# A change to a kernel

A Trainium2 kernel in raw Bass. Each change is traced through the code before it is run; then its result is given, and at the end why.

## The inputs

From the reference program:

~~~python
D_MODEL = 1024
BATCH = 1
SEQ = 512
DEPTH = 2
HEAD_DIM = 64
FOX_HEADS = (3 * D_MODEL) // (8 * HEAD_DIM)
FOX_WIDTH = FOX_HEADS * HEAD_DIM
DIFF_QK_DIM = 32
DIFF_V_DIM = 2 * DIFF_QK_DIM
DIFF_HEADS = D_MODEL // (4 * DIFF_V_DIM)
DIFF_WIDTH = DIFF_HEADS * DIFF_V_DIM
SGU_HEAD_DIM = 64
SGU_WIDTH = D_MODEL - FOX_WIDTH - DIFF_WIDTH
SGU_HEADS = SGU_WIDTH // SGU_HEAD_DIM
CHUNK = 128
Q_BLOCK = 128
IN_COLS = 3 * FOX_WIDTH + FOX_HEADS + 3 * DIFF_WIDTH + 2 * SGU_WIDTH
D_FF = 2816
ALPHA = (2 * DEPTH) ** 0.25
BETA = (8 * DEPTH) ** -0.25
LN_EPS = 1e-5
NEG_INF = -1e30
kernel_name = 'hybrid_fox_diff_sgu_macaron_deepnorm'
_drawn_inputs = setup_inputs
def setup_inputs(seed: int = 0) -> dict:
    key = jax.random.key(seed)
    ks = jax.random.split(key, 32)
    L, D, F = DEPTH, D_MODEL, D_FF
    def nrm(k, shape, scale):
        return jax.random.normal(k, shape, jnp.float32) * scale
    def gain(k, shape):
        return 1.0 + nrm(k, shape, 0.02)
    return {
        'x': nrm(ks[0], (BATCH, SEQ, D), 1.0),
        'ffn_a_w_gate': nrm(ks[1], (L, D, F), D ** -0.5),
        'ffn_a_w_up': nrm(ks[2], (L, D, F), D ** -0.5),
        'ffn_a_w_down': nrm(ks[3], (L, F, D), BETA * F ** -0.5),
        'norm_a_g': gain(ks[4], (L, D)),
        'norm_a_b': nrm(ks[5], (L, D), 0.02),
        'w_in': nrm(ks[6], (L, D, IN_COLS), D ** -0.5),
        'fox_f_bias': jax.random.uniform(ks[7], (L, FOX_HEADS), jnp.float32, 1.0, 4.0),
        'diff_lambda_q1': nrm(ks[8], (L, DIFF_QK_DIM), 0.1),
        'diff_lambda_k1': nrm(ks[9], (L, DIFF_QK_DIM), 0.1),
        'diff_lambda_q2': nrm(ks[10], (L, DIFF_QK_DIM), 0.1),
        'diff_lambda_k2': nrm(ks[11], (L, DIFF_QK_DIM), 0.1),
        'diff_norm_g': gain(ks[12], (L, DIFF_WIDTH)),
        'sgu_norm_g': gain(ks[13], (L, SGU_WIDTH)),
        'sgu_norm_b': nrm(ks[14], (L, SGU_WIDTH), 0.02),
        'sgu_w_s': nrm(ks[15], (L, SGU_HEADS, CHUNK, CHUNK), CHUNK ** -0.5),
        'sgu_b_s': 1.0 + nrm(ks[16], (L, SGU_HEADS, CHUNK), 0.1),
        'w_out': nrm(ks[17], (L, D, D), BETA * D ** -0.5),
        'norm_m_g': gain(ks[18], (L, D)),
        'norm_m_b': nrm(ks[19], (L, D), 0.02),
        'ffn_b_w_gate': nrm(ks[20], (L, D, F), D ** -0.5),
        'ffn_b_w_up': nrm(ks[21], (L, D, F), D ** -0.5),
        'ffn_b_w_down': nrm(ks[22], (L, F, D), BETA * F ** -0.5),
        'norm_b_g': gain(ks[23], (L, D)),
        'norm_b_b': nrm(ks[24], (L, D), 0.02),
    }
def setup_inputs(seed=0):
    import zlib
    import numpy as np
    out = dict(_drawn_inputs(seed))
    spreads = {}
    factors = {'diff_lambda_q1': 2.923,
     'diff_lambda_k1': 7.174,
     'diff_lambda_q2': 3.924,
     'diff_lambda_k2': 3.282,
     'diff_norm_g': 22.378,
     'sgu_norm_g': 32.903,
     'sgu_norm_b': 33.629,
     'sgu_b_s': 2.892}
    for name, (base, spread) in spreads.items():
        noise = np.random.default_rng([zlib.crc32(name.encode()), seed]).standard_normal(out[name].shape)
        drawn = base * np.exp(spread * noise) if base else spread * noise
        out[name] = __import__('jax').numpy.asarray(drawn.astype(out[name].dtype))
    for name, factor in factors.items():
        out[name] = (out[name] * factor).astype(out[name].dtype)
    return out
~~~

## The kernel

This version passes the check below. Parts that the changes do not touch are left out, as marked.

~~~python
from contextlib import ExitStack
import math
import numpy as np
import concourse.bass as bass
from concourse import mybir
ALU = mybir.AluOpType
ACT = mybir.ActivationFunctionType
F32 = mybir.dt.float32
F32R = mybir.dt.float32r
AX = mybir.AxisListType
P = 128
L = 2
D = 1024
S = 512
F = 2816
NT = S // P
NC = D // P
NPAIR = F // P // 2
HD = 64
FOX_H, DIFF_H, SGU_H = 6, 4, 6
FOX_W, DIFF_W, SGU_W = FOX_H * HD, DIFF_H * HD, SGU_H * HD
# ... lines 22 to 36 left out
F_AT = SGU_W
V_PARTS = [(SGU_W + FOX_H, 0, 122), (SGU_W, 122, 128), (0, 250, 390)]
KHALF = NC // 2
NAT_HALF = 256
SLOT = 2 * D
BODIES = FOX_P + DIFF_P
# ... lines 43 to 50 left out
STEPS = 2 * NT
# ... lines 52 to 55 left out
NAT_BANK = [0, 0, 4]
DIFF_AT = [1, 3]
PAIRS = [FOX_P + DIFF_AT.index(b) if b in DIFF_AT else b // 2 for b in range(BODIES)]
ALL = BODIES * STEPS
# ... lines 60 to 68 left out
HALF = S // 2
SEVEN = [("A11", "B11"), ("S3", "T3"), ("S1", "T1"), ("S2", "T2"), ("A12", "B21"), ("A22", "T4"), ("S4", "B22")]
# ... lines 71 to 74 left out
AHEAD = 1
HELD = 1
HALF_BANKS = [(2, 3, 4, 5), (6, 7, 4, 5)]
def build(nc, x_in, a_w, b_w, d_w, gb_row, gb_col, mix_row, mix_col, ws_in, lamv, out):
    ctx = ExitStack()
    with ctx:
        def sb(name, shape, dt=F32):
            return ctx.enter_context(nc.sbuf_tensor(name, shape, dt))
        def sem(name):
            return ctx.enter_context(nc.semaphore(name))
        stacks = nc.dram_tensor("stacks", [BODIES, 2, STACK, 4, S], F32, kind="Internal").ap()
        psum = ctx.enter_context(nc.psum_tensor("psum", [P, 8, 512], F32))
        bank = [psum[:, i, :] for i in range(8)]
# ... lines 88 to 90 left out
        xhi = sb("xhi", [P, NC, S], F32R)
        xlo = sb("xlo", [P, NC, S], F32R)
# ... lines 93 to 100 stand in the diff
        mixc = sb("mixc", [P, SGU_H])
        ident = sb("ident", [P, P])
# ... lines 103 to 113 left out
        brow = sb("brow", [P, S], F32R)
# ... lines 115 to 125 left out
        flog = sb("flog", [P, NT, FOX_H])
        fneg = sb("fneg", [P, NT, FOX_H])
        fexp = sb("fexp", [P, NT, FOX_H])
# ... lines 129 to 135 stand in the diff
        lamp = sb("lamp", [P, L, 2, 2, 32])
        lams = sb("lams", [P, L, 2])
# ... lines 138 to 177 left out
        thi_ok = sem("thi_ok")
        tlo_ok = sem("tlo_ok")
# ... lines 180 to 193 left out
        ve_ok = sem("ve_ok")
# ... lines 195 to 201 stand in the diff
        fneg_ok = sem("fneg_ok")
# ... lines 203 to 205 left out
        cum_done = sem("cum_done")
# ... lines 207 to 214 stand in the diff
        grs_ok = sem("grs_ok")
# ... lines 216 to 223 stand in the diff
        qhi_ok = sem("qhi_ok")
# ... lines 225 to 228 left out
        rows_put = sem("rows_put")
# ... lines 230 to 244 left out
        rinv_ok = sem("rinv_ok")
# ... lines 246 to 255 stand in the diff
        dve_ok = sem("dve_ok")
# ... lines 257 to 266 left out
        fin_pool = sem("fin_pool")
# ... lines 268 to 286 stand in the diff
        h32 = {"A": s32[:, 2, :], "B": s32[:, 3, :]}
# ... lines 288 to 295 stand in the diff
        stack = [w_[:, :].rearrange("p (t n) -> p t n", t=4) for w_ in (whi["D"], wlo["D"])]
        diff_g = mixr[:, 0:DIFF_W]
        sgu_g = mixr[:, DIFF_W:DIFF_W + SGU_W]
        sgu_b = mixr[:, DIFF_W + SGU_W:DIFF_W + 2 * SGU_W]
        f_bias = mixr[:, DIFF_W + 2 * SGU_W:]
        Y_DIFF, Y_SGU = FOX_W, FOX_W + DIFF_W
# ... lines 302 to 305 left out
        def count(l, G, m):
            if m == 0:
                return l * ALL + G + 1
# ... lines 309 to 311 left out
        def _(sp):
# ... lines 313 to 339 left out
            sp.dma_start(nat[:, 0:2, :], x_in[:, 0:2, :]).then_inc(x_landed, 16)
# ... lines 341 to 344 left out
            for l in range(L):
                fill("B", l * B_ALL)
                fill("D", l * D_ALL)
                if l == 0:
                    sp.wait_ge(pos_ok, 1 + DIFF_H)
# ... lines 350 to 356 stand in the diff
                                    sp.dma_start(stacks[b, h, STACK - 1:STACK, 2 + m, :],
                                                 brow[32 * i:32 * i + 1, :].bitcast(F32)).then_inc(rows_put, 16)
# ... lines 359 to 361 left out
                sp.wait_ge(tlo_ok, (2 * l + 1) * SEVENS)
# ... lines 363 to 367 left out
                sp.dma_start(wsr, ws_in[bass.ds(l, 1), :, :].rearrange("a p n -> (a p) n")).then_inc(ws_landed, 16)
# ... lines 369 to 373 left out
                def put_query(b):
                    hi, lo = stage(b)[0:2]
                    sp.wait_ge(qk_ok, (l * BODIES + b) * 2 + 1)
                    put(b, 0, (hi, hi, lo), q_put)
                def put_key(b):
                    hi, lo = stage(b)[2:4]
# ... lines 380 to 406 left out
            for n, t in enumerate((1, 2, 3, 0)):
# ... lines 408 to 411 left out
                sp.dma_start(out[:, t, :], nat[:, t, :]).then_inc(out_done, 16)
            sp.wait_ge(out_done, 16 * NT)
        @block.gpsimd
        def _(pool):
            g = nc.gpsimd
            n = 0
            def done(ins):
                nonlocal n
                n += 1
                ins.then_inc(const_ok, 1)
# ... lines 422 to 425 left out
            done(g.memset(mask, 0.0))
            done(g.memset(since[:, :], 1.0))
            for h in range(DIFF_H):
                done(g.memset(slopes[:, h:h + 1], -SLOPES[h]))
            done(g.memset(half[:, :], -0.5))
# ... lines 431 to 437 stand in the diff
            for l in range(L):
                done(g.memset(olam[:, l:l + 1], 1.0 - LAM_INIT[l]))
                done(g.memset(ilam[:, l:l + 1], LAM_INIT[l]))
            for p in range(BODIES):
                done(g.memset(qscale[:, p:p + 1], (HD // 2) ** -0.5 if p in DIFF_AT else HD ** -0.5))
            pool.wait_ge(const_ok, n)
            done(g.affine_select(out=mask, in_=mask, compare_op=ALU.is_ge, fill=NEG, base=0,
                                 pattern=[[-1, P]], channel_multiplier=1))
            done(g.affine_select(out=since[:, :], in_=since[:, :], compare_op=ALU.is_ge, fill=0.0, base=-3 * P,
                                 pattern=[[1, 7 * P]], channel_multiplier=-1))
            pool.wait_ge(const_ok, n)
            g.iota(pos, pattern=[[1, S]], base=0, channel_multiplier=0,
# ... lines 450 to 452 left out
            for h in range(DIFF_H):
                pool.wait_ge(pos_ok, 1 + h)
                g.tensor_tensor(brow[32 * h:32 * h + 1, :], pos, slopes[64:65, h:h + 1].broadcast_to([1, S]),
                                ALU.mult).then_inc(pos_ok, 1)
# ... lines 457 to 459 left out
            def scale_gain(q):
                pool.wait_ge(gbr_landed, 16 * q + 16)
                for w in range(2):
                    g.tensor_tensor(gbr[:, w, :], gbr[:, w, :], alpha[:, :].broadcast_to([P, D]), ALU.mult).then_inc(rs_step, 1)
            def residual(l, j):
# ... lines 465 to 470 left out
                def gain(t):
                    g.tensor_tensor(res[:, t, :], nat[:, t, :], gbr[:, 0, :], ALU.mult).then_inc(rs_step, 1)
                def bias(t, k):
                    pool.wait_ge(rs_step, s0 + 2 + k)
                    g.tensor_tensor(res[:, t, :], res[:, t, :], gbr[:, 1, :], ALU.add).then_inc(res_ok, 1)
# ... lines 476 to 489 left out
            def root(v, out_, in_, step, k, ready, n_):
                g.tensor_tensor(v, in_, eps[:, :].broadcast_to([P, n_]), ALU.add).then_inc(step, 1)
# ... lines 492 to 506 left out
            for l in range(L):
# ... lines 508 to 552 left out
                for h, lo_done in enumerate((None, lo_ok["B"])):
                    pool.wait_ge(hi_ok["B"], l * B_ALL + B_WO + 1)
                    c = slice(h * D, h * D + D)
                    ins = g.tensor_tensor(wlo["B"][:, c], raw["B"][:, c], whi["B"][:, c].bitcast(F32), ALU.subtract)
# ... lines 557 to 574 left out
                g.tensor_tensor(wlo["A"][:, :], raw["A"][:, :], whi["A"][:, :].bitcast(F32),
                                ALU.subtract).then_inc(lo_ok["A"], 1)
# ... lines 577 to 588 left out
        def _(act):
# ... lines 590 to 618 left out
            def ffn(l, f):
                turn_z(3 * l + 2 * f, l * B_ALL + f * B_FFN2, l * Y_ALL + f * Y_FFN2)
                def pair(i, last):
# ... lines 622 to 632 left out
                    a.activation(hhi["A"], h32["A"], ACT.Copy).then_inc(hhi_ok["A"], 1)
# ... lines 634 to 637 left out
                    for h in range(2):
                        act.wait_ge(h32_ok["B"], it * 2 + h + 1 + AHEAD)
                        a.activation(hhi["B"][:, h * 256:h * 256 + 256], h32["B"][:, h * 256:h * 256 + 256],
                                     ACT.Copy).then_inc(hhi_ok["B"], 1)
                    if not last:
                        split("B", l * B_ALL + f * B_FFN2 + i + 1)
                def seven(j):
# ... lines 645 to 651 left out
                    a.activation(hi7[:, A_AT["A11"], :], h32["A"][:, 0:HALF], ACT.Copy).then_inc(a1_hi, 1)
                    act.wait_ge(s3_ok, n + 1)
                    a.activation(hi7[:, A_AT["S3"], :], sums[:, S_AT["S3"], :], ACT.Copy).then_inc(a1_hi, 1)
# ... lines 655 to 661 stand in the diff
                                     ACT.Silu).then_inc(silu_ok["B"], 1)
                    act.wait_ge(h32_ok["B"], it * 2 + 2 + AHEAD)
                    a.activation(hi7[:, A_AT["A12"]:A_AT["A22"] + 1, :],
                                 h32["B"].rearrange("p (a n) -> p a n", a=2), ACT.Copy).then_inc(a2_hi, 1)
                    act.wait_ge(s12_ok, 2 * n + 2)
                    a.activation(hi7[:, A_AT["S1"]:A_AT["S2"] + 1, :],
                                 sums[:, S_AT["S1"]:S_AT["S2"] + 1, :], ACT.Copy).then_inc(s12_hi, 1)
                    act.wait_ge(s4_ok, n + 1)
                    a.activation(hi7[:, A_AT["S4"], :], sums[:, S_AT["S4"], :], ACT.Copy).then_inc(s4_hi, 1)
# ... lines 671 to 679 left out
            for l in range(L):
                ffn(l, 0)
                turn_z(3 * l + 1, l * B_ALL + B_NAT, l * Y_ALL + Y_WO)
                def query(b):
# ... lines 684 to 686 left out
                    a.activation(stage(b)[0], bank[6][:, :], ACT.Copy, scale=qscale[:, b:b + 1]).then_inc(qhi_ok, 1)
                def key(b):
# ... lines 689 to 691 left out
                    a.activation(stage(b)[2], bank[7][:, :], ACT.Copy).then_inc(khi_ok, 1)
# ... lines 693 to 702 left out
                for j in range(NPROJ):
                    lo, at, n_ = V_PARTS[j]
# ... lines 705 to 714 left out
                    if j == 0:
                        act.wait_ge(rows_put, 16 * 18)
                        act.wait_ge(rs_step, (3 * l + 1) * 7 + 2 + NT)
                    for t in range(NT):
                        src = bank[t + NAT_BANK[j]]
                        if j == 0:
# ... lines 721 to 730 stand in the diff
                        split("A", l * A_ALL + A_NATS[1])
                        key(0)
                        act.wait_ge(fneg_ok, l + 1)
# ... lines 734 to 741 stand in the diff
                    for m in range(2 if is_diff(G) else 1):
                        act.wait_ge(max_ok[m], count(l, G, m))
                        if G >= 2:
                            act.wait_ge(pt_done, l * ALL + G - 1)
                        w = (G % NT + 1) * P
# ... lines 747 to 757 stand in the diff
                    b = 6 + i % 2 if i < len(EARLY) else 1 + 2 * (i % 2)
                    a.activation(xhi[:, c, :], bank[b][:, :], ACT.Copy).then_inc(ythi_ok, 1)
                def wo_half(s, n, h):
                    act.wait_ge(landed[s], n * 16 + 16)
                    c = slice(h * D, h * D + D)
                    ins = a.activation(whi[s][:, c], raw[s][:, c], ACT.Copy)
# ... lines 764 to 767 left out
                act.wait_ge(sgu_done, (l + 1) * (SGU_H // 2))
                act.wait_ge(gbr_landed, 16 * (3 * l + 2) + 16)
                for w in range(2):
                    a.activation(gbr[:, w, :], gbr[:, w, :], ACT.Copy, scale=ALPHA).then_inc(rs_step, 1)
                query(1)
                query_half(2)
                for G in range(ALL):
# ... lines 775 to 781 stand in the diff
                    if k == NT and b < EARLY_BODY:
# ... lines 783 to 787 left out
                    if b == BODIES - 1:
                        if k in LATE_TURNS:
                            y_hi(LATE_TURNS[k])
# ... lines 791 to 797 stand in the diff
                y_hi(NC - 1)
# ... lines 799 to 803 left out
        def _(pe):
            t_ = nc.tensor
            def product(out_, pairs, start=True, stop=True, check=False):
                n = 3 * len(pairs)
                k = 0
                for (shi, slo), (mhi, mlo) in pairs:
                    for a_, b_ in ((shi, mhi), (shi, mlo), (slo, mhi)):
                        k += 1
                        ins = t_.matmul(out_, a_, b_, start=(start and k == 1), stop=(stop and k == n), skip_group_check=check)
                return ins
# ... lines 814 to 817 left out
            def turn_z(q, h, y):
                for t in range(2):
# ... lines 820 to 825 left out
                    for i in range(NT):
# ... lines 827 to 831 left out
                        for c in (2 * i, 2 * i + 1):
                            lo = (c % 2) * HALF + t * P
# ... lines 834 to 878 left out
            def seventh(n, d, k):
                a_, b_ = SEVEN[k]
# ... lines 881 to 916 left out
            def late_weights(l, n):
                pe.wait_ge(yt_ok, l * NC + len(EARLY) + n + 1)
                ready, at = [(dw_ok, l + 1), (lo_ok["D"], l * D_ALL + D_WO + 1 + AHEAD),
# ... lines 920 to 928 left out
            def ffn(l, f):
                def gate_up(s, i, halved=False, between=None):
# ... lines 931 to 933 left out
                    def chunk(h, c):
                        lo, n_ = (0, S) if h is None else (h * HALF, HALF)
# ... lines 936 to 1023 left out
            def heads(l):
                def scores(G):
                    b, k = divmod(G, STEPS)
                    hh, t = divmod(k, NT)
                    n_ = (t + 1) * P
# ... lines 1029 to 1032 left out
                    for m in range(maps):
# ... lines 1034 to 1036 left out
                        for n in (range(2) if maps == 1 else (m,)):
                            t_.matmul(bank[i][:, 0:n_], tile[0:STACK, n, t * P:t * P + P], tile[0:STACK, 2 + n, 0:n_],
                                      start=(n == 0 or maps == 2), stop=False)
                        t_.matmul(bank[i][:, t * P:n_], identr[:, :], maskr[:, :], start=False, stop=True).then_inc(s_done[m], 1)
                def turn_p(G):
# ... lines 1042 to 1045 left out
                    pe.wait_ge(o_ok, l * ALL + max(G - 1, 0) + AHEAD)
                    for e in range(G % NT + 1):
                        ins = t_.transpose(bank[4 + G % 2][:, e * P:e * P + P], s32[:, 2 * (G % 2), e * P:e * P + P], ident[:, :])
                    ins.then_inc(pt_done, 1)
# ... lines 1050 to 1063 stand in the diff
                    if k == 0 and b <= EARLY_BODY:
                        between = early(l) if b == EARLY_BODY else project(l, b + 2)
                    scores(G)
                    next(between, None)
                    if G >= 2:
                        values(G - 2)
# ... lines 1070 to 1075 left out
                values(ALL - 2)
                early_output(l, 6, 3)
                turn_p(ALL - 1)
# ... lines 1079 to 1102 left out
            for l in range(L):
                ffn(l, 0)
                def natural(j, halved=False):
                    n_a, n_b = l * A_ALL + A_NATS[j], l * B_ALL + B_NAT + j
                    def half_group(s, h, c):
                        lo = 0 if s == "A" else NAT_HALF
                        for t in range(NT) if h is None else (2 * h, 2 * h + 1):
                            ins = product(bank[t][:, lo:lo + NAT_HALF], [(x(c, t * P, P), w(s, c * NAT_HALF, NAT_HALF))],
                                          start=(c == 0), stop=(c == NC - 1))
                        return ins
                    def chunk(i, c):
                        s = "A" if c < KHALF else "B"
                        for t in range(NT):
                            ins = product(bank[t + NAT_BANK[j]][:, 0:NAT_N[j]],
                                          [(x(c, t * P, P), w(s, c % KHALF * 512, NAT_N[j]))],
# ... lines 1118 to 1123 stand in the diff
                        pe.wait_ge(lo_ok["B"], n_b + 1 + AHEAD)
                        for c in range(NC):
# ... lines 1126 to 1128 left out
                    if j == 2:
                        pe.wait_ge(nat_free["B"], l * NT + AHEAD)
# ... lines 1131 to 1144 left out
                def cumulate():
                    pe.wait_ge(lf_ok, l + 1)
                    for b in range(NT):
                        ins = t_.matmul(bank[4][0:FOX_H, :], lf[:, b, :], since[:, (3 - b) * P:(3 - b) * P + S],
# ... lines 1149 to 1151 left out
                for _ in project(l, 0):
                    pass
# ... lines 1154 to 1165 stand in the diff
                for _ in project(l, 1):
                    pass
                pe.wait_ge(sgu_out, l * SGU_H + SGU_H)
# ... lines 1169 to 1172 left out
        def _(dve):
            v = nc.vector
            def f32(ap):
                return ap.bitcast(F32)
            def split(s, n):
                dve.wait_ge(hi_ok[s], n + 1)
                v.tensor_tensor(wlo[s][:, :], raw[s][:, :], f32(whi[s][:, :]), ALU.subtract).then_inc(lo_ok[s], 1)
            def half_chunk(q, h, c):
# ... lines 1181 to 1185 left out
                if c >= 1:
                    dve.wait_ge(xhi_ok, n)
                    v.tensor_tensor(xlo[:, c - 1, t], x32[c - 1], f32(xhi[:, c - 1, t]), ALU.subtract).then_inc(x_ok, 1)
            def turn(q, b_fill, begun):
                for h in range(2):
                    for c in range(begun if h == 0 else 0, NC + 1):
                        half_chunk(q, h, c)
                        if h == 0 and c == (5 if begun else 4):
# ... lines 1194 to 1196 left out
                            v.tensor_scalar(nat[:, last, :], res[:, last, :], mv[:, last, 0:1], rstd[:, last:last + 1],
                                            ALU.subtract, ALU.mult).then_inc(zd_ok, 1)
                    if h == 0:
                        split("B", b_fill)
            def accumulate(o, b, scale, step):
                t, hf = divmod(o, 2)
                r = res[:, t, hf * 512:hf * 512 + 512]
                v.scalar_tensor_tensor(out=r, in0=bank[b][:, :], scalar=scale, in1=r,
                                       op0=ALU.mult, op1=ALU.add).then_inc(step, 1)
            def add(y, o, scale):
# ... lines 1207 to 1249 left out
            def ffn(l, f):
# ... lines 1251 to 1256 left out
                    v.tensor_tensor(h32["A"], silu["A"], bank[1][:, :], ALU.mult).then_inc(h32_ok["A"], 1)
                    split("A", l * A_ALL + f * A_FFN2 + i + 1)
                    dve.wait_ge(hhi_ok["A"], n + 1 + AHEAD)
                    v.tensor_tensor(hlo["A"], h32["A"], f32(hhi["A"]), ALU.subtract).then_inc(h_ok["A"], 1)
# ... lines 1261 to 1270 left out
                def weight_sums(n, d, k):
# ... lines 1272 to 1277 left out
                    else:
                        dve.wait_ge(t_ok, 4 * n + 2)
                        v.tensor_tensor(t2, b22, b12, ALU.subtract).then_inc(t_ok, 1)
                        dve.wait_ge(t_ok, 4 * n + 3)
                        v.tensor_tensor(t4, t2, b21, ALU.subtract).then_inc(t_ok, 1)
                def gather(n, k):
# ... lines 1284 to 1286 left out
                    v.scalar_tensor_tensor(out=to, in0=psum[:, 4 + k % 2 * 2:6 + k % 2 * 2, :], scalar=0.5 * sign, in1=to,
                                           op0=ALU.mult, op1=ALU.add).then_inc(m_free, 1)
                def fold(k):
# ... lines 1290 to 1293 left out
                    def add_to(y, x, after=None):
                        if after is not None:
                            dve.wait_ge(fold_ok, q * 8 + after)
                        v.tensor_tensor(y, y, x, ALU.add).then_inc(fold_ok, 1)
# ... lines 1298 to 1313 left out
                def seven(j, more=True):
# ... lines 1315 to 1320 left out
                    def low(k, raw_, n_=1):
                        c = slice(A_AT[k], A_AT[k] + n_)
                        return v.tensor_tensor(lo7[:, c, :], raw_, f32(hi7[:, c, :]), ALU.subtract)
                    dve.wait_ge(silu_ok["A"], it + 1)
                    v.tensor_tensor(h32["A"], silu["A"], bank[1][:, :], ALU.mult).then_inc(h32_ok["A"], 1)
                    dve.wait_ge(h32_ok["A"], it + 1 + AHEAD)
                    v.tensor_tensor(s3, a11, a21, ALU.subtract).then_inc(s3_ok, 1)
                    split("A", l * A_ALL + f * A_FFN2 + i + 1)
                    dve.wait_ge(a1_hi, 2 * n + 2)
                    low("A11", a11.rearrange("p (a n) -> p a n", a=1))
# ... lines 1331 to 1337 stand in the diff
                        v.tensor_tensor(h32["B"][:, t], silu["B"][:, t], bank[3][:, t], ALU.mult).then_inc(h32_ok["B"], 1)
                    dve.wait_ge(h32_ok["B"], it * 2 + 2 + AHEAD)
                    v.tensor_tensor(s1, a21, a22, ALU.add).then_inc(s12_ok, 1)
                    dve.wait_ge(s12_ok, 2 * n + 1)
                    v.tensor_tensor(s2, s1, a11, ALU.subtract).then_inc(s12_ok, 1)
                    dve.wait_ge(s12_ok, 2 * n + 2)
                    v.tensor_tensor(s4, a12, s2, ALU.subtract).then_inc(s4_ok, 1)
# ... lines 1345 to 1364 left out
                        fold(3)
# ... lines 1366 to 1373 stand in the diff
                with dve.Fori(0, SEVENS - 1) as j:
# ... lines 1375 to 1384 left out
            counted_ahead = [y_ok, lo_ok["A"], lo_ok["B"], lo_ok["D"], y_done, h32_ok["A"], h32_ok["B"], hhi_ok["A"],
                             hhi_ok["B"], nat_free["A"], nat_free["B"], pv_done, o_ok, m_free]
# ... lines 1387 to 1389 left out
            v.tensor_tensor(lamp[:, :, :, 0, :], lamp[:, :, :, 0, :], lamp[:, :, :, 1, :], ALU.mult).then_inc(lam_step, 1)
            dve.wait_ge(lam_step, 1)
            v.tensor_reduce(lams[:, :, :], lamp[:, :, :, 0, :], AX.X, ALU.add).then_inc(lam_step, 1)
            dve.wait_ge(lame_ok, 1)
            v.tensor_tensor(nlam[:, :], lame[:, :, 1], lame[:, :, 0], ALU.subtract).then_inc(lam_step, 1)
            dve.wait_ge(lam_step, 3)
            dve.wait_ge(const_ok, CONSTS)
            v.tensor_tensor(nlam[:, :], nlam[:, :], ilam[:, :], ALU.subtract).then_inc(lam_step, 1)
# ... lines 1398 to 1402 left out
            for l in range(L):
# ... lines 1404 to 1407 left out
                v.tensor_scalar(diff_g, diff_g, olam[:, bass.ds(l, 1)], None, ALU.mult).then_inc(dgs_ok, 1)
                split("A", l * A_ALL + A_QKS[0])
                split("B", l * B_ALL + B_NAT + 1)
                def query(b):
                    dve.wait_ge(qhi_ok, l * BODIES + b + 1)
                    v.scalar_tensor_tensor(out=stage(b)[1], in0=bank[6][:, :], scalar=qscale[:, b:b + 1],
                                           in1=f32(stage(b)[0]), op0=ALU.mult, op1=ALU.subtract).then_inc(qk_ok, 1)
# ... lines 1415 to 1430 stand in the diff
                dve.wait_ge(gate_ok, l * NT + NT)
                for t in range(NT):
                    v.bn_stats(gst[:, t, :], nat[:, t, 0:SGU_W]).then_inc(gst_ok, 1)
                query(0)
                dve.wait_ge(gst_ok, l * NT + NT)
# ... lines 1436 to 1443 stand in the diff
                v.scalar_tensor_tensor(out=lf[:, :, :], in0=flog[:, :, :], scalar=0.0, in1=fln[:, :, :],
                                       op0=ALU.min, op1=ALU.subtract).then_inc(lf_ok, 1)
                dve.wait_ge(grs_ok, l + 1)
                for t in range(NT):
                    v.tensor_scalar(nat[:, t, 0:SGU_W], nat[:, t, 0:SGU_W], gmv[:, t, 0:1], grs[:, t:t + 1],
                                    ALU.subtract, ALU.mult).then_inc(gn_ok, 1)
                for t in range(NT):
                    dve.wait_ge(gn_ok, l * NT + t + 1)
                    v.tensor_tensor(nat[:, t, 0:SGU_W], nat[:, t, 0:SGU_W], sgu_g, ALU.mult).then_inc(gg_ok, 1)
# ... lines 1453 to 1467 stand in the diff
                    o = bank[1 + h // 2][:, (h % 2) * 256:(h % 2) * 256 + 256].rearrange("p (c n) -> p c n", c=NT)
                    u = nat[:, :, Y_SGU + h * HD:Y_SGU + h * HD + HD]
                    v.scalar_tensor_tensor(out=u, in0=o, scalar=mixc[:, h:h + 1], in1=u, op0=ALU.add,
                                           op1=ALU.mult).then_inc(sgu_out, 1)
                def y_lo(i):
# ... lines 1473 to 1475 left out
                    v.tensor_tensor(xlo[:, c, :], bank[b][:, :], f32(xhi[:, c, :]), ALU.subtract).then_inc(yt_ok, 1)
# ... lines 1477 to 1481 left out
                def rms(p, stage):
                    pair = l * DIFF_P + p
                    lo = Y_DIFF + p * 2 * HD
                    yd = nat[:, :, lo:lo + 2 * HD]
                    if stage == 0:
                        dve.wait_ge(o_ok, l * ALL + (DIFF_AT[p] + 1) * STEPS + AHEAD)
                        v.scalar_tensor_tensor(out=sq[:, :, :], in0=yd, scalar=1.0 / HD, in1=yd, op0=ALU.mult,
                                               op1=ALU.mult).then_inc(sq_ok, 1)
                    elif stage == 1:
                        dve.wait_ge(sq_ok, pair + 1)
                        v.tensor_reduce(dms[:, p * STEPS:p * STEPS + STEPS], sq[:, :, :].rearrange("p t (h n) -> p (t h) n", n=HD),
                                        AX.X, ALU.add).then_inc(dms_ok, 1)
                    elif stage == 2:
                        dve.wait_ge(drs_ok, pair + 1)
                        for t in range(NT):
                            yt = yd[:, t, :].rearrange("p (h n) -> p h n", n=HD)
                            i = p * STEPS + 2 * t
                            v.tensor_tensor(yt, yt, drs[:, i:i + 2].broadcast_to([P, 2, HD]), ALU.mult).then_inc(dn_ok, 1)
                    else:
                        dve.wait_ge(dgs_ok, l + 1)
                        for t in range(NT):
                            dve.wait_ge(dn_ok, pair * NT + t + 1)
                            ins = v.tensor_tensor(yd[:, t, :], yd[:, t, :], diff_g[:, p * 2 * HD:(p + 1) * 2 * HD], ALU.mult)
                        ins.then_inc(y_ok, 1)
                def row_max(G):
                    w_ = (G % NT + 1) * P
# ... lines 1508 to 1512 left out
                def inverse(G):
                    dve.wait_ge(exp_ok[0], count(l, G, 0))
                    i = 2 * (G % 2)
                    v.reciprocal(rinv[:, G % STEPS, 0:1], rsum[:, i:i + 1]).then_inc(rinv_ok, 1)
                def mix(G):
# ... lines 1518 to 1521 left out
                    v.reciprocal(rinv[:, j, :], rsum[:, i:i + 2]).then_inc(rinv_ok, 1)
                    dve.wait_ge(rinv_ok, l * ALL + G + 1)
                    v.tensor_scalar(wlam[:, j:j + 1], rinv[:, j, 1:2], rsum[:, i:i + 1], nlam1[:, :],
                                    ALU.mult, ALU.mult).then_inc(wlam_ok, 1)
                    dve.wait_ge(wlam_ok, count(l, G, 1))
# ... lines 1527 to 1537 stand in the diff
                    dve.wait_ge(pv_done, l * ALL + G + 1 + AHEAD)
                    c = PAIRS[b] * 2 * HD + hh * HD
# ... lines 1540 to 1549 stand in the diff
                for G in range(ALL):
                    b, k = divmod(G, STEPS)
# ... lines 1552 to 1556 left out
                        inverse(G - 1)
                    if G >= 2:
# ... lines 1559 to 1566 stand in the diff
                        query(b + 2)
# ... lines 1568 to 1572 left out
                    if b in RMS_AT and k in RMS_AT[b]:
                        rms(DIFF_AT.index(b - 1), RMS_AT[b].index(k))
# ... lines 1575 to 1581 stand in the diff
                dve.wait_ge(wo_free, l * 8 + 8)
                last_outputs(l, 1, l * Y_ALL + Y_WO, 1.0)
                ffn(l, 1)
            dve.wait_ge(gbr_landed, 16 * 3 * L + 16)
            for n, t in enumerate((1, 2, 3)):
# ... lines 1587 to 1589 left out
                v.scalar_tensor_tensor(out=nat[:, t, :], in0=res[:, t, :], scalar=mv[:, t, 0:1], in1=gbr[:, 0, :],
                                       op0=ALU.subtract, op1=ALU.mult).then_inc(fin_step, 1)
                dve.wait_ge(fin_step, n + 1)
                v.scalar_tensor_tensor(out=nat[:, t, :], in0=nat[:, t, :], scalar=rstd[:, t:t + 1], in1=gbr[:, 1, :],
                                       op0=ALU.mult, op1=ALU.add).then_inc(fin_ok, 1)
# ... lines 1595 to 1605 left out
    A, B, Dn = [], [], []
# ... lines 1607 to 1624 left out
    A, B, Dn = np.concatenate(A + [A[0][0:1]]), np.concatenate(B), np.concatenate(Dn)
# ... lines 1626 to 1654 left out
~~~

## The check

Each version is built for the chip and then run in the instruction-level simulator with its race detector on. The run must end, and the outputs must be finite and agree with the reference within bounds. A version can fail by a data race, a semaphore race, a deadlock, NaN or inf, wrong values, a read of memory that it has not written, or a refusal by the build. The simulator fills memory that was never written with NaN and refuses most reads of bytes that still belong to an earlier tile. The race detector takes semaphore waits and drains, with what follows from them, as order. Queue order serves between TensorE's matmuls and transposes, except in the row-tile case below; on another engine it does not order a compute instruction's write after an earlier compute instruction's read, whatever the distance. It also counts as data races, when nothing orders them, two engines on one PSUM bank and 32-partition quadrant, reads included; two matmuls from different row tiles of one tiling mode into one bank and quadrant; and two Pool instructions in which different Q7 cores both read or both write the same 16 partitions, the cores being counted from each operand's start partition. A wait on an engine's compute instruction covers its earlier compute instructions. Most reads of SBUF or PSUM bytes last written under another tensor's name are refused, padding included.

## Change 1, to the kernel above

~~~diff
--- before.py
+++ after.py
@@ -93,8 +93,9 @@
         res = sb("res", [P, NT, D])
         nat = sb("nat", [P, NT, D])
         s32 = sb("s32", [P, 4, 512])
-        hl = sb("hl", [P, 9, 512], F32R)
-        vals = sb("vals", [P, NT, 2, FOX_W + DIFF_W], F32R)
+        hl = sb("hl", [P, 10, 512], F32R)
+        vals = sb("vals", [P, NT, FOX_W + DIFF_W])
+        thi = sb("thi", [P, 3 * 512], F32R)
         gbr = sb("gbr", [P, 2, D])
         gbc = sb("gbc", [P, 2, NC])
         mix = sb("mix", [P, MIX + NT * 2 * HD])
@@ -129,7 +130,6 @@
         fln = sb("fln", [P, NT, FOX_H])
         lf = sb("lf", [P, NT, FOX_H])
         negm = sb("negm", [P, 4])
-        olo = sb("olo", [P, 2, HD])
         rsum = sb("rsum", [P, 4])
         rinv = sb("rinv", [P, STEPS, 2])
         wlam = sb("wlam", [P, STEPS])
@@ -195,7 +195,6 @@
         rstd_ok = sem("rstd_ok")
         nmr_step = sem("nmr_step")
         nmr_ok = sem("nmr_ok")
-        vhi_ok = sem("vhi_ok")
         nat_free = {s: sem(f"nat_free_{s}") for s in "AB"}
         gate_ok = sem("gate_ok")
         f_ok = sem("f_ok")
@@ -207,8 +206,6 @@
         chi_ok = sem("chi_ok")
         c_ok = sem("c_ok")
         ws_tri = sem("ws_tri")
-        wshi_ok = sem("wshi_ok")
-        wslo_ok = sem("wslo_ok")
         gst_ok = sem("gst_ok")
         gmv_ok = sem("gmv_ok")
         gve_ok = sem("gve_ok")
@@ -216,8 +213,6 @@
         gn_ok = sem("gn_ok")
         gg_ok = sem("gg_ok")
         gb_ok = sem("gb_ok")
-        ghi_ok = sem("ghi_ok")
-        glo_ok = sem("glo_ok")
         sgu_done = sem("sgu_done")
         sgu_out = sem("sgu_out")
         q_done = sem("q_done")
@@ -246,10 +241,8 @@
         wlam_ok = sem("wlam_ok")
         mixp_ok = sem("mixp_ok")
         pt_done = sem("pt_done")
-        pthi_ok = sem("pthi_ok")
-        pt_ok = sem("pt_ok")
+        p_ok = sem("p_ok")
         pv_done = sem("pv_done")
-        olo_ok = sem("olo_ok")
         o_ok = sem("o_ok")
         sq_ok = sem("sq_ok")
         dms_ok = sem("dms_ok")
@@ -268,19 +261,13 @@
         out_done = sem("out_done")
         wsr = s32[:, 0:2, :].rearrange("p a n -> p (a n)")[:, 0:SGU_H * P]
         hlf = hl[:, :, :].rearrange("p a n -> p (a n)")
-        ghi = hlf[:, 0:NT * SGU_W].rearrange("p (t n) -> p t n", t=NT)
-        glo = hlf[:, NT * SGU_W:2 * NT * SGU_W].rearrange("p (t n) -> p t n", t=NT)
-        wshi = hlf[:, 2 * NT * SGU_W:2 * NT * SGU_W + SGU_H * P]
-        wslo = hlf[:, 2 * NT * SGU_W + SGU_H * P:2 * NT * SGU_W + 2 * SGU_H * P]
         x32 = [s32[:, c // 2, (c % 2) * HALF:(c % 2) * HALF + HALF] for c in range(NC)]
-        vhi, vlo = vals[:, :, 0, :], vals[:, :, 1, :]
         mixr = mix[:, 0:MIX]
         sq = mix[:, MIX:].rearrange("p (t n) -> p t n", t=NT)
         hi7 = hlf[:, 0:7 * HALF].rearrange("p (a n) -> p a n", a=7)
         lo7 = hlf[:, 7 * HALF:14 * HALF].rearrange("p (a n) -> p a n", a=7)
         sums = s32[:, 0:2, :].rearrange("p a (b n) -> p (a b) n", b=2)
-        valf = vals[:, :, :, :].rearrange("p t a n -> p (t a n)")
-        thi, tlo = valf[:, 0:3 * 512], valf[:, 3 * 512:6 * 512]
+        tlo = hlf[:, 7 * 512:10 * 512]
         tsum = mix[:, 0:3 * 512]
         sum_q = {k: nat[:, i, :].rearrange("p (a n) -> p a n", a=2) for i, k in enumerate((0, 2, 3, 1))}
         silu = {"A": s32[:, 0, :], "B": s32[:, 1, :]}
@@ -288,8 +275,7 @@
         hhi = {"A": hl[:, 0, :], "B": hl[:, 2, :]}
         hlo = {"A": hl[:, 1, :], "B": hl[:, 3, :]}
         qhi, qlo, khi, klo = (hl[:, i, :] for i in range(4))
-        pthi = [hl[:, 4, :], hl[:, 5, :]]
-        ptlo = [hl[:, 6, :], hl[:, 7, :]]
+        pt = [s32[:, 1, :], s32[:, 3, :]]
         pos = res[64:65, 0, 0:S]
         mask = res[:, 1, 0:P]
         stages = [[wlo["D"][:, i * S:(i + 1) * S] for i in range(4)], [qhi, qlo, khi, klo]]
@@ -350,7 +336,7 @@
                     for b in range(BODIES):
                         for h in range(2):
                             sp.dma_start(stacks[b, h, STACK - 1:STACK, 0:2, :],
-                                         vals[0:1, 0:2, 0, 0:S].bitcast(F32)).then_inc(rows_put, 16)
+                                         vals[0:1, 0:2, 0:S]).then_inc(rows_put, 16)
                             if b in DIFF_AT:
                                 i = 2 * DIFF_AT.index(b) + h
                                 for m in range(2):
@@ -431,7 +417,7 @@
             done(g.memset(alpha[:, :], ALPHA))
             done(g.memset(eps[:, :], EPS))
             done(g.memset(mone[:, :], -1.0))
-            done(g.memset(vals[0:1, 0:2, 0, 0:S].bitcast(F32), -1.0))
+            done(g.memset(vals[0:1, 0:2, 0:S], -1.0))
             done(g.memset(mv[:, :, :], 0.0))
             g.memset(rstd[:, :], 1.0).then_inc(rstd_ok, NT)
             g.memset(nmr[:, :], 0.0).then_inc(nmr_ok, NT)
@@ -655,7 +641,7 @@
                     act.wait_ge(t_ok, 4 * n + 2)
                     split("D", l * D_ALL + f * D_FFN2 + i)
                     act.wait_ge(t_ok, 4 * n + 4)
-                    a.activation(thi, tsum, ACT.Copy).then_inc(thi_ok, 1)
+                    a.activation(thi[:, :], tsum, ACT.Copy).then_inc(thi_ok, 1)
                     act.wait_ge(used["B"], l * BU_ALL + f * BU_FFN2 + i + 1)
                     for h in range(2):
                         a.activation(silu["B"][:, h * HALF:h * HALF + HALF], bank[2][:, h * HALF:h * HALF + HALF],
@@ -721,10 +707,8 @@
                             a.activation(nat[:, t, 0:SGU_W], src[:, 0:SGU_W], ACT.Gelu_apprx_tanh).then_inc(gate_ok, 1)
                         elif j == 1:
                             a.activation(nat[:, t, Y_SGU:Y_SGU + SGU_W], src[:, 0:SGU_W], ACT.Gelu_apprx_tanh)
-                        a.activation(vhi[:, t, at:at + n_], src[:, lo:lo + n_], ACT.Copy).then_inc(vhi_ok, 1)
+                        a.activation(vals[:, t, at:at + n_], src[:, lo:lo + n_], ACT.Copy).then_inc(nat_free["AAB"[j]], 1)
                     if j == 0:
-                        act.wait_ge(ws_tri, l + 1)
-                        a.activation(wshi, wsr, ACT.Copy).then_inc(wshi_ok, 1)
                         act.wait_ge(y_done, (l * Y_ALL + Y_WO) * 8 + AHEAD)
                         query(0)
                         act.wait_ge(used["A"], l * AU_ALL + A_QKS[0] + 1)
@@ -734,8 +718,6 @@
                         a.activation(fexp[:, :, :], fneg[:, :, :], ACT.Exp).then_inc(fexp_ok, 1)
                         act.wait_ge(fexp_ok, l + 1)
                         a.activation(fln[:, :, :], fexp[:, :, :], ACT.Ln, bias=1.0).then_inc(fln_ok, 1)
-                        act.wait_ge(gb_ok, NT * l + NT)
-                        a.activation(ghi, nat[:, :, 0:SGU_W], ACT.Copy).then_inc(ghi_ok, 1)
                         act.wait_ge(cum_done, l + 1)
                         a.activation(brow[0:FOX_H, :], bank[4][0:FOX_H, :], ACT.Copy).then_inc(chi_ok, 1)
                 def exp(G):
@@ -747,11 +729,11 @@
                         i = 2 * (G % 2) + m
                         a.activation(bank[i][:, 0:w] if m else s32[:, i, 0:w], bank[i][:, 0:w], ACT.Exp, bias=negm[:, i:i + 1],
                                      accum_out=rsum[:, i:i + 1]).then_inc(exp_ok[m], 1)
-                def p_hi(G):
+                def p_out(G):
                     w = (G % NT + 1) * P
                     act.wait_ge(pt_done, l * ALL + G + 1)
                     act.wait_ge(pv_done, l * ALL + max(G - 1, 0) + AHEAD)
-                    a.activation(pthi[G % 2][:, 0:w], bank[4 + G % 2][:, 0:w], ACT.Copy).then_inc(pthi_ok, 1)
+                    a.activation(pt[G % 2][:, 0:w], bank[4 + G % 2][:, 0:w], ACT.Copy).then_inc(p_ok, 1)
                 def y_hi(i):
                     act.wait_ge(yt_done, l * NC + i + 1)
                     c = (EARLY + LATE)[i][0]
@@ -775,7 +757,7 @@
                     b, k = divmod(G, STEPS)
                     exp(G)
                     if G:
-                        p_hi(G - 1)
+                        p_out(G - 1)
                     if k == 0 and b + 1 < BODIES:
                         key(b + 1)
                         key_half(b + 2)
@@ -791,7 +773,7 @@
                         if k in (NT, NT + 1):
                             act.wait_ge(s_done[0], count(l, ALL - STEPS + NT - 1, 0))
                             wo_half("D", l * D_ALL + D_WO, k - NT)
-                p_hi(ALL - 1)
+                p_out(ALL - 1)
                 act.wait_ge(wo_b_done, l + 1)
                 wo_half("B", l * B_ALL + B_WO + 1, 0)
                 wo_half("B", l * B_ALL + B_WO + 1, 1)
@@ -1050,14 +1032,11 @@
                 def values(G):
                     b, k = divmod(G, STEPS)
                     hh, t = divmod(k, NT)
-                    pe.wait_ge(pt_ok, l * ALL + G + 1)
+                    pe.wait_ge(p_ok, l * ALL + G + 1)
                     vc = PAIRS[b] * 2 * HD + hh * HD
-                    both = bank[4 + G % 2][:, 0:2 * HD].rearrange("p (a n) -> p a n", a=2)
                     for e in range(t + 1):
-                        t_.matmul(both, pthi[G % 2][:, e * P:e * P + P], vals[:, e, :, vc:vc + HD],
-                                  start=(e == 0), stop=(e == t), skip_group_check=True)
-                        ins = t_.matmul(both[:, 0, :], ptlo[G % 2][:, e * P:e * P + P], vhi[:, e, vc:vc + HD],
-                                        start=False, stop=(e == t), skip_group_check=True)
+                        ins = t_.matmul(bank[4 + G % 2][:, 0:HD], pt[G % 2][:, e * P:e * P + P], vals[:, e, vc:vc + HD],
+                                        start=(e == 0), stop=(e == t))
                     ins.then_inc(pv_done, 1)
                 for G in range(ALL):
                     b, k = divmod(G, STEPS)
@@ -1118,6 +1097,8 @@
                                           start=(i == 0), stop=(i == NC - 1))
                         return ins
                     pe.wait_ge(nat_free["A"], l * 2 * NT + min(j, 1) * NT + AHEAD)
+                    if j == 1:
+                        pe.wait_ge(f_ok, l * NT + NT)
                     if halved:
                         first(3 * l + 1, l * Y_ALL + Y_WO, n_a, lambda h, c: half_group("A", h, c),
                               lambda: down(l, 0, NPAIR - 1, range(8 - HELD, 8))).then_inc(used["A"], 1)
@@ -1154,12 +1135,11 @@
                 natural(1)
                 natural(2)
                 pe.wait_ge(nat_free["A"], l * 2 * NT + 2 * NT + AHEAD)
-                pe.wait_ge(wslo_ok, l + 1)
-                pe.wait_ge(glo_ok, l + 1)
+                pe.wait_ge(ws_tri, l + 1)
+                pe.wait_ge(gb_ok, l * NT + NT)
                 for h in range(SGU_H):
                     o = bank[1 + h // 2][:, (h % 2) * 256:(h % 2) * 256 + 256].rearrange("p (c n) -> p c n", c=NT)
-                    ins = product(o, [((wshi[:, h * P:h * P + P], wslo[:, h * P:h * P + P]),
-                                       (ghi[:, :, h * HD:h * HD + HD], glo[:, :, h * HD:h * HD + HD]))])
+                    ins = t_.matmul(o, wsr[:, h * P:h * P + P], nat[:, :, h * HD:h * HD + HD], start=True, stop=True)
                     if h % 2:
                         ins.then_inc(sgu_done, 1)
                 pe.wait_ge(nat_free["B"], l * NT + NT + AHEAD)
@@ -1331,7 +1311,7 @@
                     low("S3", sums[:, S_AT["S3"]:S_AT["S3"] + 1, :]).then_inc(a1_lo, 1)
                     split("D", d)
                     dve.wait_ge(thi_ok, n + 1)
-                    v.tensor_tensor(tlo, tsum, f32(thi), ALU.subtract).then_inc(tlo_ok, 1)
+                    v.tensor_tensor(tlo, tsum, f32(thi[:, :]), ALU.subtract).then_inc(tlo_ok, 1)
                     for h in range(2):
                         t = slice(h * HALF, h * HALF + HALF)
                         dve.wait_ge(silu_ok["B"], it * 2 + h + 1)
@@ -1366,8 +1346,6 @@
                 pair(0)
                 add_outputs(l * Y_ALL + f * Y_FFN2, 0.5, NT * (3 * l + 2 * f))
                 split("B", l * B_ALL + f * B_FFN2 + 1)
-                if (l, f) == (0, 0):
-                    dve.wait_ge(rows_put, 16 * 18)
                 for k in range(2):
                     weight_sums((2 * l + f) * SEVENS, l * D_ALL + f * D_FFN2 + 1, k)
                 dve.wait_ge(q_zero, 2 * l + f + 1)
@@ -1415,16 +1393,9 @@
                 def key(b):
                     dve.wait_ge(khi_ok, l * BODIES + b + 1)
                     v.tensor_tensor(stage(b)[3], bank[7][:, :], f32(stage(b)[2]), ALU.subtract).then_inc(qk_ok, 1)
-                def values(j):
-                    lo, at, n_ = V_PARTS[j]
-                    for t in range(NT):
-                        src = bank[t + NAT_BANK[j]]
-                        dve.wait_ge(vhi_ok, l * 3 * NT + j * NT + t + 1)
-                        if j == 0:
-                            v.tensor_tensor(flog[:, t, :], src[:, F_AT:F_AT + FOX_H], f_bias, ALU.add).then_inc(f_ok, 1)
-                        v.tensor_tensor(vlo[:, t, at:at + n_], src[:, lo:lo + n_], f32(vhi[:, t, at:at + n_]),
-                                        ALU.subtract).then_inc(nat_free["AAB"[j]], 1)
-                values(0)
+                for t in range(NT):
+                    dve.wait_ge(gate_ok, l * NT + t + 1)
+                    v.tensor_tensor(flog[:, t, :], bank[t + NAT_BANK[0]][:, F_AT:F_AT + FOX_H], f_bias, ALU.add).then_inc(f_ok, 1)
                 dve.wait_ge(f_ok, l * NT + NT)
                 v.scalar_tensor_tensor(out=fneg[:, :, :], in0=flog[:, :, :], scalar=-1.0, in1=flog[:, :, :],
                                        op0=ALU.mult, op1=ALU.min).then_inc(fneg_ok, 1)
@@ -1436,8 +1407,6 @@
                 wait_here(4)
                 for t in range(NT):
                     v.bn_aggr(gmv[:, t, :], gst[:, t, :]).then_inc(gmv_ok, 1)
-                dve.wait_ge(wshi_ok, l + 1)
-                v.tensor_tensor(wslo, wsr, f32(wshi), ALU.subtract).then_inc(wslo_ok, 1)
                 split("A", l * A_ALL + A_NATS[1])
                 key(0)
                 dve.wait_ge(fln_ok, l + 1)
@@ -1453,15 +1422,11 @@
                 for t in range(NT):
                     dve.wait_ge(gg_ok, l * NT + t + 1)
                     v.tensor_tensor(nat[:, t, 0:SGU_W], nat[:, t, 0:SGU_W], sgu_b, ALU.add).then_inc(gb_ok, 1)
-                dve.wait_ge(ghi_ok, l + 1)
-                v.tensor_tensor(glo, nat[:, :, 0:SGU_W], f32(ghi), ALU.subtract).then_inc(glo_ok, 1)
                 dve.wait_ge(chi_ok, l + 1)
                 v.tensor_tensor(brow[32:32 + FOX_H, :], bank[4][0:FOX_H, :], f32(brow[0:FOX_H, :]),
                                 ALU.subtract).then_inc(c_ok, 1)
                 split("B", l * B_ALL + B_NAT + 2)
                 split("A", l * A_ALL + A_NATS[2])
-                values(1)
-                values(2)
                 for h in range(SGU_H):
                     if h % 2 == 0:
                         dve.wait_ge(sgu_done, l * (SGU_H // 2) + h // 2 + 1)
@@ -1527,11 +1492,6 @@
                     w_ = (G % NT + 1) * P
                     v.scalar_tensor_tensor(out=s32[:, i, 0:w_], in0=bank[i + 1][:, 0:w_], scalar=wlam[:, j:j + 1],
                                            in1=s32[:, i, 0:w_], op0=ALU.mult, op1=ALU.add).then_inc(mixp_ok, 1)
-                def p_lo(G):
-                    w_ = (G % NT + 1) * P
-                    dve.wait_ge(pthi_ok, l * ALL + G + 1)
-                    v.tensor_tensor(ptlo[G % 2][:, 0:w_], bank[4 + G % 2][:, 0:w_], f32(pthi[G % 2][:, 0:w_]),
-                                    ALU.subtract).then_inc(pt_ok, 1)
                 def output(G):
                     b, j = divmod(G, STEPS)
                     hh, t = divmod(j, NT)
@@ -1540,10 +1500,7 @@
                     o = nat[:, t, c:c + HD]
                     dve.wait_ge(rinv_ok, l * ALL + G + 1)
                     b_ = bank[4 + G % 2]
-                    v.tensor_scalar(olo[:, G % 2, :], b_[:, HD:2 * HD], rinv[:, j, 0:1], None, ALU.mult).then_inc(olo_ok, 1)
-                    dve.wait_ge(olo_ok, l * ALL + G + 1)
-                    v.scalar_tensor_tensor(out=o, in0=b_[:, 0:HD], scalar=rinv[:, j, 0:1], in1=olo[:, G % 2, :],
-                                           op0=ALU.mult, op1=ALU.add).then_inc(o_ok, 1)
+                    v.tensor_scalar(o, b_[:, 0:HD], rinv[:, j, 0:1], None, ALU.mult).then_inc(o_ok, 1)
                 query(1)
                 dve.wait_ge(nlam1_ok, l + 1)
                 wait_here(5)
@@ -1559,8 +1516,6 @@
                         output(G - 2)
                     if is_diff(G):
                         mix(G)
-                    if G:
-                        p_lo(G - 1)
                     if k == 0 and b + 1 < BODIES:
                         key(b + 1)
                     if k == NT and b < EARLY_BODY:
@@ -1575,7 +1530,6 @@
                 inverse(ALL - 1)
                 output(ALL - 2)
                 early_add(6)
-                p_lo(ALL - 1)
                 early_add(7)
                 output(ALL - 1)
                 y_lo(NC - 1)
~~~

### Trace

1. The hunks, in order.
 - `hl` goes from 9 to 10 rows. `vals` becomes one F32 plane [P,4,640], `thi` becomes its own F32R tensor, and `olo` goes.
 - Semaphores `vhi_ok`, `wshi_ok`, `wslo_ok`, `ghi_ok`, `glo_ok`, `pthi_ok`, `pt_ok` and `olo_ok` go; `p_ok` comes.
 - Views: `ghi/glo/wshi/wslo`, `vhi/vlo`, `pthi/ptlo` go. `tlo` is rows 7-9 of `hl`; `pt` is `s32[:, 1]` and `s32[:, 3]`.
 - SP's stack DMA and Pool's -1 memset use the new `vals` shape.
 - ACT: `thi[:, :]`; the value copy writes `vals` and increments `nat_free`; `wshi` and `ghi` copies go; `p_hi` becomes `p_out`.
 - PE: `values` does one fp32 matmul per `e`; `natural(1)` waits on `f_ok`; the SGU product reads `wsr` and `nat` directly.
 - DVE: the `rows_put` wait goes; `values(j)` is replaced by a `flog` loop on `gate_ok`; `wslo`, `glo` and `p_lo` go; `output` is one instruction.

2. Space. Per partition: `hl` +2048 bytes, `vals` 20480 to 10240, `thi` +6144, `olo` -512. The net is -2560 bytes, so nothing grows.

3. Do the moved `thi` and `tlo` overlap live bytes? `hi7` and `lo7` take 14*256 = 3584 elements, which is rows 0 to 6 of `hl`; `tlo` takes elements 3584 to 5119, which is rows 7 to 9. They are disjoint. The DVE wait on `rows_put` guarded the old `tlo`, which lay in `vals` under the -1 rows still being stored by DMA; `tlo` is no longer there. ACT keeps `act.wait_ge(rows_put, 16 * 18)` before its first write of `vals`, which covers the remaining overlap.

4. Are the new matmul operands legal and written? `pt` and `vals` are both F32, as are `wsr` and `nat`; the printed `cumulate` already multiplies F32 `lf` by F32 `since`. `values` writes 64 columns of one bank with start at `e == 0` and stop at `e == t`. Each SGU output is 4*64 = 256 columns, half a bank, a single product with start and stop set. Two such groups share a bank, but the first has finished accumulating before the second clears the bits, and bits, not data, are cleared, as the Trainium skill's PSUM page says. The result stands.

5. Does `wsr` live long enough? It covers `s32[:, 0]` and 256 columns of `s32[:, 1]`. PE waits `ws_tri` at l+1 and `gb_ok` at 4l+4 before reading. The next printed writer is ACT's `exp(0)` into `s32[:, 0]`, and before it ACT waits `sgu_done` at (l+1)*3, which follows the last pair of heads. `p_out(0)`, into `s32[:, 1]`, comes later still.

6. The `pt` ring. `p_out(G)` writes slot G%2 after `pt_done` and after `pv_done >= l*ALL + max(G-1,0) + 1`. For G=0 that is all of the previous layer; for G=2 it is l*64+2, one value product and the count ahead, hence values(0), the last reader of slot 0; for G=63 it is l*64+63, hence values(61). `exp` with m=0 and `mix` touch only `s32` rows 0 and 2. PE's `values(G)` waits `p_ok` at l*64+G+1, the increment of the ACT copy that reads the bank, before overwriting bank 4+G%2. DVE no longer reads that bank before the product. `output(G)` waits `pv_done`, so its read is ordered.

7. `nat_free` changes its incrementing engine from DVE to ACT. Can the count ahead be confused with an ACT increment? For l=0, j=0 PE waits 1, and ACT's increments follow products issued after that wait, so the starting increment must come first. The waits 5 and 9 at layer 0 are then four and eight ACT copies, issued in order. No ambiguity shows there.

8. The `flog` loop. The old DVE line waited `vhi_ok`, incremented by ACT's last read of bank t, and then read `src[:, F_AT:F_AT + FOX_H]`. The new line waits `gate_ok` at l*4+t+1. On ACT, for j=0, the order in each trip is: Gelu of `src[:, 0:SGU_W]` into `nat`, incrementing `gate_ok`; then `a.activation(vals[:, t, at:at + n_], src[:, lo:lo + n_], ACT.Copy)`, incrementing `nat_free`. Does the second ACT read share a bank with DVE's read?

9. Numbers for t=0, l=0: `NAT_BANK[0]` is 0, so `src` is bank 0. `V_PARTS[0]` is (390, 0, 122), so ACT's copy reads columns 390 to 511 of bank 0 on all 128 partitions. `F_AT` is 384, so DVE reads columns 384 to 389 of bank 0 on all 128 partitions. When Gelu completes, `gate_ok` becomes 1; DVE may start at once, and ACT's next instruction is that copy. No wait stands between the two ACT lines: the `if`/`elif` branches and the copy are printed together. ACT does not wait on `f_ok`, and DVE does not wait on `nat_free`. The columns differ, but the bank and all four quadrants are the same.

10. The Trainium skill's PSUM page states that reads by ScalarE and VectorE on one bank and quadrant collide too, even at disjoint columns, and the check counts reads. Trips t=1 and t=2 repeat this on banks 1 and 2; t=3 on bank 3 (`gate_ok` 4). For t=1, waiting `gate_ok` 2 orders only ACT's bank 0 copy before it, not the bank 1 copy. The new PE wait `f_ok >= l*NT + NT` in `natural(1)` protects bank reuse by TensorE and says nothing about ACT against DVE.

11. Remaining places. `output` writes `nat` columns below 640 after `pv_done`, which follows PE's SGU reads in its queue. `vals` is rewritten in the next layer after its value products have been consumed through `pv_done` and `o_ok`. Some lines around `cumulate` and bank 4 are left out; nothing in them could order the pair of step 9, since both instruction sequences there are printed.

12. Weighing: space, operand legality, the `pt` ring, `wsr` and `nat_free` all hold. The unordered pair, ACT's value copy and DVE's `flog` add on banks 0 to 3, exists on every schedule from layer 0 on, because the removed `vhi_ok` wait was the only order between them. The forecast is a data race reported as a PSUM bank conflict; values would otherwise have little reason to fail.

Verdict before the run: it fails with a data race (chance of passing: 4 in 100).

### Result

The version failed with a data race.

~~~text
PsumBankConflict: PSUM bank conflict (core 0): DVE READ(psum) and the earlier Activation READ(psum) both use PSUM bank 0, partitions 0-31, and nothing orders them: the earlier instruction is Activation instruction #169 and engine DVE is only synchronized with Activation instructions through #168.
Prior Instruction I-1395 : ACT Activation out=[dt.float32@vals_set:[[2560, 128], [1, 122]]] in=[dt.float32@psum_set+390:[[4096, 128], [1, 122]], 0, 1, 0] func=ActivationFunctionType.Copy  update:S[nat_free_A]++1
Current Instruction I-8750 : DVE TensorTensor wait:S[gate_ok]>=1 out=[dt.float32@flog_set:[[24, 128], [1, 6]]] in=[dt.float32@psum_set+384:[[4096, 128], [1, 6]], dt.float32@mix_set+1024:[[1542, 128], [1, 6]]] op=AluOpType.add  update:S[f_ok]++1
~~~

## Trying a fix

Steps 8 to 10 found it: Activation #169, updating `nat_free_A`, is the `vals` copy from column 390 of bank 0; DVE's read from column 384 waits only `gate_ok` at 1, hence #168. The add needs that copy's own count, one ahead.

~~~diff
--- before.py
+++ after.py
@@ -1395,5 +1395,5 @@
                     v.tensor_tensor(stage(b)[3], bank[7][:, :], f32(stage(b)[2]), ALU.subtract).then_inc(qk_ok, 1)
                 for t in range(NT):
-                    dve.wait_ge(gate_ok, l * NT + t + 1)
+                    dve.wait_ge(nat_free["A"], l * 2 * NT + t + 1 + AHEAD)
                     v.tensor_tensor(flog[:, t, :], bank[t + NAT_BANK[0]][:, F_AT:F_AT + FOX_H], f_bias, ALU.add).then_inc(f_ok, 1)
                 dve.wait_ge(f_ok, l * NT + NT)
~~~

The new counts are 2 to 5 in layer 0 and 10 to 13 in layer 1, each the `vals` copy of bank t, which follows Gelu in ACT's order. ACT's copies for j=1 come only after PE's `f_ok` wait, so they cannot be mistaken, and the copies do not wait for DVE, so no cycle arises. The remaining risk is an order once supplied by a removed wait in unprinted lines, or accuracy of the direct fp32 products. Chance of passing: 83 in 100.

The patched version passed the check.

The run confirms that no conflict remains under the check; the patched version was not run on a chip. The patch cures the fault and keeps the rest of the change. It gives up the overlap of each `flog` add with ACT's copy from the same bank. In the forecast, "the copies do not wait for DVE" is too wide: through PE they wait for DVE's earlier work, but not for this add, so no cycle arises.

## Why change 1 failed

The deciding rule is in the Trainium skill's PSUM page and in the check: two engines on one bank and quadrant conflict, read against read and disjoint columns included. Before the change, `dve.wait_ge(vhi_ok, ...)`, counted by ACT's copy itself, stood before the add. A chip would be harmed when the two reads overlap: the page measured `PSUM_COLLISION` and mostly wrong data for colliding readers.

The trace in hindsight. The trace's forecast was right, and steps 8 to 10 decided it. Step 6 is false in its numbers: "l*64+2", "for G=63 it is l*64+63", "values(61)" and "l*64+G+1". `rows_put` reaches 18 DMAs, 2*BODIES + 8, so BODIES is 5, STEPS is 8 and ALL is 40. The terms are l*40+2 and l*40+G+1, and the last slot write, G=39, waits l*40+39, hence values(37). Its ordering argument stands. The patched version keeps the rest of the change and passes, so the doubts in steps 3 to 7 are settled for the checker.

To carry over. When a change replaces or removes a wait before a PSUM access, check that the waits which remain, directly or through a chain, still order it against every access of another engine to the same bank and quadrant, even if both only read disjoint columns. A count raised by an earlier instruction of that engine does not cover its later access.
